# A change to a kernel

A Trainium2 kernel in raw Bass. Each change is traced through the code before it is run; then its result is given, and at the end why.

## The inputs

From the reference program:

~~~python
D_MODEL = 1024
BATCH = 1
SEQ = 512
DEPTH = 1
GLA_HEADS = 4
GLA_KEY_DIM = D_MODEL // 2
GLA_VALUE_DIM = D_MODEL
GLA_HEAD_K = GLA_KEY_DIM // GLA_HEADS
GLA_HEAD_V = GLA_VALUE_DIM // GLA_HEADS
GATE_RANK = 16
GATE_NORMALIZER = 16.0
CHUNK = 64
POOL_GROUPS = 4
POOL_WIDTH = D_MODEL // 2
POOL_GROUP_W = POOL_WIDTH // POOL_GROUPS
POOL_OUT_GROUP_W = D_MODEL // POOL_GROUPS
POOL_WINDOWS = (2, 4, 8, 16)
N_BRANCHES = 2
D_FF = -(-8 * D_MODEL // (3 * 256)) * 256
IN_WIDTH = 2 * GLA_KEY_DIM + 2 * GLA_VALUE_DIM + 2 * GATE_RANK + POOL_WIDTH + N_BRANCHES * D_MODEL
EPS = 1e-6
ATTN_HEADS = 8
ATTN_HEAD_DIM = 64
ATTN_WIDTH = ATTN_HEADS * ATTN_HEAD_DIM
DILATED_PATTERNS = ((128, 1), (512, 4), (2048, 16))
ATTN_BLOCK = 128
N_BUCKETS = 32
MAX_DISTANCE = 2048
NEG_INF = -1e30
HGRN_HEADS = 8
HGRN_KEY_DIM = 128
HGRN_VAL_DIM = 128
HGRN_FDIM = HGRN_HEADS * HGRN_KEY_DIM
HGRN_WIDTH = HGRN_HEADS * HGRN_VAL_DIM
HGRN_CHUNK = 64
_drawn_inputs = setup_inputs
def setup_inputs(seed=0):
    out = dict(first_inputs(seed))
    for name, value in second_inputs(seed + 1).items():
        if name != "x":
            out[name + "_2"] = value
    return out
def setup_inputs(seed=0):
    import zlib
    import numpy as np
    out = dict(_drawn_inputs(seed))
    spreads = {}
    factors = {'b_decay_fwd': 5.754,
     'b_decay_bwd': 5.541,
     'gla_norm': 3.584,
     'b_ada_2': 3.353,
     'norm_g_2': 2.896,
     'hgrn_onorm_g_2': 4.064,
     'hgrn_lb_2': 5.58}
    for name, (base, spread) in spreads.items():
        noise = np.random.default_rng([zlib.crc32(name.encode()), seed]).standard_normal(out[name].shape)
        drawn = base * np.exp(spread * noise) if base else spread * noise
        out[name] = __import__('jax').numpy.asarray(drawn.astype(out[name].dtype))
    for name, factor in factors.items():
        out[name] = (out[name] * factor).astype(out[name].dtype)
    return out
~~~

## The kernel

This version passes the check below. Parts that the changes do not touch are left out, as marked.

~~~python
import concourse.bass as bass
from concourse import mybir
from contextlib import ExitStack
import math
import numpy as np
P = 128
DM = 1024
# ... lines 8 to 13 stand in the diff
LR = 2 * RANK
POOL_WINDOWS = (2, 4, 8, 16)
NG = len(POOL_WINDOWS)
PAD = 8
D_FF = 2816
FT = D_FF // P
# ... lines 20 to 32 left out
C_Q, C_K, C_V, C_R = 0, 512, 1024, 2048
# ... lines 34 to 40 left out
R_NM, R_GN, R_PS, R_NF, R_BF, R_BB, R_NG2, R_ADA = 0, 8, 16, 24, 32, 36, 40, 48
R_LB0, R_LB1, R_NFIN, R_C, R_ON, R_FG = 72, 80, 88, 96, 104, 105
U_LR, U_HEAD, U_C, U_POOL, U_BR, U_OUT = 0, 1, 17, 23, 24, 28
# ... lines 44 to 59 left out
def shape_constants():
    f = np.float32
    ident = np.eye(P, dtype=f)
# ... lines 63 to 67 left out
    for lev in range(S_LEVELS):
        half = 1 << lev
# ... lines 70 to 75 left out
    for g, w in enumerate(POOL_WINDOWS):
        for c in range(PAD):
            for side, pos in ((0, c), (1, L - PAD + c)):
                lo, hi = max(pos - w // 2, 0), min(pos + w - w // 2, L)
# ... lines 80 to 94 left out
def build(nc, inp, out):
# ... lines 96 to 102 left out
    raw = at("raw", 0, [P, 2, 16 * P])
    whi = at("whi", 16, [P, 2, 16 * P], f32r)
    wlo = at("wlo", 32, [P, 2, 16 * P], f32r)
    hhi = at("hhi", 48, [P, KT, L], f32r)
    hlo = at("hlo", 64, [P, KT, L], f32r)
    xres = at("xres", 80, [P, KT, L])
    sig_ga = at("sig_ga", 80, [P, KT, L])
    S0 = 96
    ident = at("ident", S0, [P, P])
# ... lines 112 to 114 left out
    vcol = at("vcol", S0 + 1, [P, P])
# ... lines 116 to 124 left out
    xss, xrs = amax[:, 0, :], amax[:, 1, :]
# ... lines 126 to 136 left out
    xnat = at("xnat", A0 + 16, [P, TT, DM])
    grow = at("grow", A0 + 33, [KT, P])
    vrow = at("vrow", A0 + 32, [P, P])
# ... lines 140 to 143 left out
    nsq = at("nsq", A0, [P, 2, L])
# ... lines 145 to 149 left out
    wlr = at("wlr", A0 + 58, [P, KT, LR])
# ... lines 151 to 219 left out
    with ctx:
        acc = [ctx.enter_context(nc.psum_tensor(f"acc{b}", [P, L], f32)) for b in range(4)]
        M = [ctx.enter_context(nc.psum_tensor(f"mid{b}", [P, L], f32)) for b in range(4)]
# ... lines 223 to 225 left out
        s_acc_free = [sem(f"acc_free{b}") for b in range(4)]
        s_unit_in = [sem(f"unit_in{b}") for b in range(2)]
# ... lines 228 to 230 left out
        s_acc_full = sem("acc_full")
        s_x_tr = sem("x_tr")
        s_x_res = sem("x_res")
        s_x_n = sem("x_n")
        s_x_rms = sem("x_rms")
        s_x_sq = sem("x_sq")
# ... lines 237 to 325 left out
        s_n_hi = sem("n_hi")
        s_n_lo = sem("n_lo")
        s_norm_acc = sem("norm_acc")
        s_norm_hi = sem("norm_hi")
        s_norm_ht = sem("norm_ht")
        s_norm_lo = sem("norm_lo")
# ... lines 332 to 348 left out
        s_r_sig = sem("r_sig")
        s_rows_in = sem("rows_in")
        s_col_mm = sem("col_mm")
        s_cols = sem("cols")
# ... lines 353 to 355 left out
        s_unit_hi = sem("unit_hi")
        s_unit_lo = sem("unit_lo")
# ... lines 358 to 361 left out
        s_x_in = [sem(f"x_in{t}") for t in range(TT)]
# ... lines 363 to 369 left out
        s_y_act = sem("y_act")
        s_y_dve = sem("y_dve")
        s_gsq_sum = sem("gsq_sum")
        s_y_out = sem("y_out")
# ... lines 374 to 386 stand in the diff
            return M[d][:, n * DV:(n + 1) * DV] if n < 2 else M[2][:, d * DV:(d + 1) * DV]
        def cols(t, k):
            return t[:, ds(k, 1), :].rearrange("p a n -> p (a n)") if not isinstance(k, int) else t[:, k, :]
# ... lines 390 to 397 left out
        def split_hi(act, u, slot, n=16 * P, lin=None, head=False):
            act.wait_ge(s_unit_in[slot], (head_count if head else unit_count)(u, slot))
            if later(used_before(u, lin)):
                act.wait_ge(s_acc_full, used_before(u, lin))
            nc.scalar.activation(whi[:, slot, 0:n], raw[:, slot, 0:n], ACT.Copy).then_inc(s_unit_hi, 1)
        def split_lo(pool, u, slot, n=16 * P):
            pool.wait_ge(s_unit_hi, u + 1)
            nc.gpsimd.tensor_tensor(wlo[:, slot, 0:n], raw[:, slot, 0:n], whi[:, slot, 0:n].bitcast(f32),
                                    ALU.subtract).then_inc(s_unit_lo, 1)
        def unit_count(u, slot):
            if isinstance(u, int):
                return 32 * ((u + 1) // 2) if u < U_POOL else 32 * (u // 2)
            return (u - slot) * 16
# ... lines 411 to 417 stand in the diff
                h = whi[:, slot, k * ncol + j * P:k * ncol + (j + 1) * P]
                lo = wlo[:, slot, k * ncol + j * P:k * ncol + (j + 1) * P]
                nc.tensor.matmul(acc[bank][:, :], h, xh[:, k, :], start=(k == 0), stop=False)
                nc.tensor.matmul(acc[bank][:, :], h, xl[:, k, :], start=False, stop=False)
                last = nc.tensor.matmul(acc[bank][:, :], lo, xh[:, k, :], start=False, stop=(k == nk - 1))
            last.then_inc(s_acc_full, 1)
        def pe_part(bank, slot, j, k0, k1):
            for k in range(k0, k1):
                ws = slice(k * 2 * P + j * P, k * 2 * P + (j + 1) * P)
                nc.tensor.matmul(acc[bank][:, :], whi[:, slot, ws], hhi[:, k, :], start=(k == 0), stop=False)
                nc.tensor.matmul(acc[bank][:, :], whi[:, slot, ws], hlo[:, k, :], start=False, stop=False)
                last = nc.tensor.matmul(acc[bank][:, :], wlo[:, slot, ws], hhi[:, k, :], start=False,
                                        stop=(k == KT - 1))
            if k1 == KT:
                last.then_inc(s_acc_full, 1)
        def pe_values(bank, slot, pair, xh, xl):
            for t in (2 * pair, 2 * pair + 1):
                o = acc[bank][:, (t % 2) * DV:(t % 2 + 1) * DV]
                for k in range(KT):
                    h, lo = whi[:, slot, k * DV:(k + 1) * DV], wlo[:, slot, k * DV:(k + 1) * DV]
# ... lines 438 to 441 left out
            last.then_inc(s_acc_full, 1)
# ... lines 443 to 446 left out
        def TL(u0, c, per=0, i=0):
            t = first_tile(u0) + c
            if isinstance(i, int):
                t += per * i
                return t % 4, t + 1, t // 4
            return t % 4, t + 1 + i * per, t // 4 + i * (per // 4)
# ... lines 453 to 455 left out
        w_in, w_in2 = inp["w_in"][0], inp["w_in_2"][0]
# ... lines 457 to 464 left out
        def row_load(eng, name, r):
# ... lines 466 to 468 left out
            eng.dma_start(vrow[r:r + v.shape[0], :], v).then_inc(s_rows_in, 16)
        block = ctx.enter_context(nc.Block())
        @block.sync
        def _(sp):
            def load(u, slot, src, nk=KT, ncol=2 * P):
                raw_free(sp, u)
                sp.dma_start(rawk(slot, nk, ncol), src).then_inc(s_unit_in[slot], 32)
            def load_pair(u, slot, w, ca, cb):
                raw_free(sp, u)
                sp.dma_start(rawk(slot, KT, 2 * P, 0, P), kview(w, ca, P)).then_inc(s_unit_in[slot], 16)
                sp.dma_start(rawk(slot, KT, 2 * P, P, P), kview(w, cb, P)).then_inc(s_unit_in[slot], 16)
# ... lines 480 to 494 stand in the diff
            head_loads(0, 1)
            with sp.Fori(1, GLA_HEADS) as h:
                head_loads(h, h * 4 + 1)
            for j in range(2):
                load(U_C + j, j % 2, kview(w_in, C_U + j * 256, 256))
            for j in range(4):
                load(U_C + 2 + j, j % 2, kview(w_in, C_GB + j * 256, 256))
# ... lines 502 to 506 left out
            for t in range(TT):
                sp.dma_start(xnat[:, t, :], xn[t]).then_inc(s_x_in[t], 16)
# ... lines 509 to 523 left out
            def ffn_out_load(i, j):
                u, half = U_FOUT + j + i * 4, FT // 2
                raw_free(sp, u)
                src = w_fout[(j % 2) * half * P:(j % 2 + 1) * half * P, :]
                sp.dma_start(rawk(j % 2, half, P), kview(src, i * 256 + (j // 2) * P, P))\
                    .then_inc(s_unit_in[j % 2], 32)
# ... lines 530 to 549 left out
            sp.wait_ge(s_acc_full, first_tile(U_VAL) + 1)
# ... lines 551 to 565 left out
            for wide, row in ((alpha_row, alpha_dram), (gain_row, inp["final_g_2"])):
                sp.dma_start(wide[:, :], bass.AP(tensor=row.tensor, offset=0, ap=[[0, P], [1, DM]]))\
                    .then_inc(s_rows_in, 16)
# ... lines 569 to 571 left out
            for t in range(TT):
                for h, ready in ((0, s_y_act), (1, s_y_dve)):
                    sp.wait_ge(ready, t + 1)
# ... lines 575 to 578 left out
        def _(act):
            A = nc.scalar.activation
            LN_EXP = "natural_log_exp_and_others"
            act.dma_start(grow[:, :], inp["norm_mix"][0].rearrange("(r p) -> r p", p=P)).then_inc(s_first_in, 16)
            def norm_square(n, k):
                if added(n) + max(k - 1, 0) > 0:
                    act.wait_ge(s_norm_acc, added(n) + max(k - 1, 0))
                A(nsq[:, k % 2, :], xres[:, k, :], ACT.Square).then_inc(s_norm_sq, 1)
            def norm_rs(n):
# ... lines 588 to 592 left out
                A(nrs[:, :], nrs[:, :], ACT.Exp, scale=-0.5).then_inc(s_norm_rs, 1)
            def norm_hi(n):
                for k in range(KT):
                    act.wait_ge(s_norm_ht, nth(n - 1) + k + 1)
# ... lines 597 to 622 stand in the diff
            act.wait_ge(s_acc_full, full)
            A(lrT[:, :], acc[b][:, :], ACT.Copy).then_inc(s_acc_free[b], 1)
# ... lines 625 to 631 stand in the diff
            def head_evict_qk(h):
                for c, dst, sc in ((0, gq, DK ** -0.5), (1, gk, 1.0)):
                    b, full, _ = TL(U_HEAD, c, 8, h)
                    act.wait_ge(s_acc_full, full)
                    if later(h):
# ... lines 637 to 647 stand in the diff
                t = lt[:, i % 2, :]
                A(t, M[i % 4][:, :], ACT.Abs, bias=vcol[:, R_BF + i:R_BF + i + 1]).then_inc(s_la_abs, 1)
                act.wait_ge(s_la_abs, i + 1)
                A(t, t, ACT.Exp, scale=-1.0).then_inc(s_la_exp, 1)
# ... lines 652 to 657 left out
            A(small[:, 24:32], vcol[:, R_C:R_C + KT], ACT.Sigmoid).then_inc(s_csig, 1)
            def head_evict_ga(h):
                for c in range(2):
                    b, full, _ = TL(U_HEAD, 2 + c, 8, h)
                    act.wait_ge(s_acc_full, full)
                    A(cols(sig_ga, h * 2 + c), acc[b][:, :], ACT.Sigmoid).then_inc(s_acc_free[b], 1)
            def head_evict_v(h):
                for c in range(2):
                    b, full, _ = TL(U_HEAD, 4 + c, 8, h)
                    act.wait_ge(s_acc_full, full)
# ... lines 668 to 670 left out
            def head_evict_r(h):
                for c in range(2):
                    b, full, _ = TL(U_HEAD, 6 + c, 8, h)
                    act.wait_ge(s_acc_full, full)
                    if later(h):
                        act.wait_ge(s_gfin, h * 2 + 1)
                    A(gr[:, c, :], acc[b][:, :], ACT.Sigmoid).then_inc(s_r_sig, 1)
            def derive(h):
                for d in range(2):
# ... lines 680 to 685 left out
                    A(ex[:, 0, :], b, ACT.Exp, scale=1.0 / 16).then_inc(s_gex, 1)
                    A(ex[:, 1, :], b, ACT.Exp, scale=-1.0 / 16).then_inc(s_gex, 1)
                    A(gfac[:, d, 0, 1 - d::2], last[:, d::2], ACT.Exp, scale=1.0 / 16).then_inc(s_gdec, 1)
                    A(gfac[:, d, 1, d::2], last[:, 1 - d::2], ACT.Exp, scale=1.0 / 16).then_inc(s_gdec, 1)
                    act.wait_ge(s_gdf, h * 2 + d + 1)
                    A(ex[:, 2, :], ex[:, 2, :], ACT.Exp, scale=1.0 / 16).then_inc(s_gex, 1)
            def gla_kdT(g):
                for d in range(2):
                    act.wait_ge(s_kd_tr, g * 2 + d + 1)
                    A(kdT[:, d, :, :].rearrange("p t k -> p (t k)"), M[d][:, :], ACT.Copy).then_inc(s_kdT, 1)
            def gla_squares(g):
                for j in range(2):
                    act.wait_ge(s_go, g * 2 + j + 1)
                    A(ex[:, j, :], M[j][:, :], ACT.Square).then_inc(s_gsq, 1)
            def gla_sum_hi(g):
                act.wait_ge(s_gsq_sum, g * 2 + 1)
                A(exh[:, :], ex[:, 0, :], ACT.Copy).then_inc(s_gsq, 1)
            def gla_rs(g):
                nc.scalar.preload_act_table_set(LN_EXP)
                act.wait_ge(s_gsum, g + 1)
                A(ex[:, 2, :], M[2][:, :], ACT.Ln, bias=eps_col[:, :]).then_inc(s_ln, 1)
                act.wait_ge(s_ln, g + 1)
                A(ex[:, 2, :], ex[:, 2, :], ACT.Exp, scale=-0.5).then_inc(s_grs, 1)
# ... lines 709 to 717 stand in the diff
                g = h - 1
                head_split(h, 0)
                head_evict_qk(h)
                gla_kdT(g)
                head_split(h, 1)
                head_evict_ga(h)
                head_split(h, 2)
# ... lines 725 to 727 left out
                head_split(h, 3)
# ... lines 729 to 732 left out
            for j in range(2):
                split_hi(act, U_C + j + 1, (j + 1) % 2)
                for c in range(2):
                    b, full, _ = TL(U_C, 2 * j + c)
                    act.wait_ge(s_acc_full, full)
                    act.wait_ge(s_upad_zero, 1)
                    A(upad[:, 2 * j + c, PAD:PAD + L], acc[b][:, :], ACT.Copy).then_inc(s_acc_free[b], 1)
                if j == 0:
                    gla_kdT(g)
            for j in range(4):
                if j < 3:
                    split_hi(act, U_C + 3 + j, (3 + j) % 2)
                else:
                    act.wait_ge(s_pw_in, 16)
                    act.wait_ge(s_b_ready, 8)
                    A(pwhi[:, :], pwraw[:, :], ACT.Copy).then_inc(s_unit_hi, 1)
# ... lines 749 to 754 left out
                if j == 2:
                    for m in range(NG):
                        act.wait_ge(s_gfin, 2 * GLA_HEADS + 1)
                        act.wait_ge(s_pooled, m + 1)
                        A(phi[:, m, :], upad[:, m, PAD:PAD + L], ACT.Copy).then_inc(s_p_hi, 1)
                    for k in range(KT):
                        A(ohi[:, k, :], o_all[:, k, :], ACT.Copy).then_inc(s_o_hi, 1)
                for c in range(2):
                    b, full, _ = TL(U_C, 4 + 2 * j + c)
                    act.wait_ge(s_acc_full, full)
                    act.wait_ge(s_der, 6 * GLA_HEADS)
                    A(gbm[:, 2 * j + c, :], acc[b][:, :], ACT.Sigmoid).then_inc(s_acc_free[b], 1)
            for j in range(4):
                split_hi(act, U_BR + j + 1, (j + 1) % 2, lin=first_tile(U_POOL) if j == 0 else None)
                for c in range(2):
                    k = 2 * j + c
                    act.wait_ge(s_merged, k + 1)
                    A(mhi[:, k, :], sig_ga[:, k, :], ACT.Copy).then_inc(s_merge_hi, 1)
# ... lines 773 to 863 left out
            def att_exp(g):
                for m, q in enumerate(Q_ORDER):
                    n = (q + 1) * P
                    act.wait_ge(s_amax, g * TT + m + 1)
                    for a in range(2):
                        A(apr[:, a, q, 0:n], apr[:, a, q, 0:n], ACT.Exp, bias=amax[:, a, q:q + 1],
                          accum_out=aden[:, a, q:q + 1]).then_inc(s_aexp, 1)
# ... lines 871 to 1063 left out
            for t in range(TT):
# ... lines 1065 to 1073 left out
                A(ynat[:, t, 0:L], ynat[:, t, 0:L], ACT.Copy, scale=xrs[:, t:t + 1]).then_inc(s_y_act, 1)
        @block.vector
        def _(dve):
# ... lines 1077 to 1079 left out
            def dve_low(u, slot, n=16 * P):
                dve.wait_ge(s_unit_lo, u)
                dve.wait_ge(s_unit_hi, u + 1)
                V.tensor_tensor(wlo[:, slot, 0:n], raw[:, slot, 0:n], whi[:, slot, 0:n].bitcast(f32), ALU.subtract)\
                    .then_inc(s_unit_lo, 1)
# ... lines 1085 to 1097 left out
            def norm_add(n, k):
# ... lines 1099 to 1103 left out
                V.tensor_tensor(nacc[:, :], nacc[:, :], nsq[:, k % 2, :], ALU.add).then_inc(s_norm_acc, 1)
            def norm_split(n, g, rs=nrs, shift=False):
                def low(k):
                    dve.wait_ge(s_norm_hi, nth(n + 1) + k + 1)
                    h = hhi[:, k, :].bitcast(f32)
                    if shift:
                        V.scalar_tensor_tensor(hlo[:, k, :], nht[:, k % 2, :], mod[:, k:k + 1], h, ALU.add,
                                               ALU.subtract).then_inc(s_norm_lo, 1)
                    else:
                        V.tensor_tensor(hlo[:, k, :], nht[:, k % 2, :], h, ALU.subtract).then_inc(s_norm_lo, 1)
                for k in range(KT):
                    if k > 1:
                        dve.wait_ge(s_norm_lo, nth(n + 1) + k - 1)
                    V.scalar_tensor_tensor(nht[:, k % 2, :], xres[:, k, :], g(k), rs[:, :], ALU.mult, ALU.mult)\
                        .then_inc(s_norm_ht, 1)
                    if k >= 1:
                        low(k - 1)
                low(KT - 1)
            def x_square(t):
                dve.wait_ge(s_x_in[t], 16)
                V.tensor_tensor_reduce(out=nht[:, :, :].rearrange("p a n -> p (a n)"), in0=xnat[:, t, :],
                                       in1=xnat[:, t, :], scale=1.0, scalar=0.0, op0=ALU.mult, op1=ALU.add,
                                       accum_out=xss[:, t:t + 1]).then_inc(s_x_sq, 1)
# ... lines 1127 to 1144 stand in the diff
            dve.wait_ge(s_cols, 2)
            for i in range(8):
                dve.wait_ge(s_la_abs, i + 1)
                m = M[i % 4]
                V.tensor_scalar(m[:, :], m[:, :], vcol[:, R_BF + i:R_BF + i + 1], 0.0, ALU.add, ALU.min)\
# ... lines 1150 to 1152 left out
                V.tensor_tensor(m[:, :], m[:, :], lt[:, i % 2, :], ALU.subtract).then_inc(s_la, 1)
# ... lines 1154 to 1157 left out
            dve.wait_ge(s_cols, 2)
# ... lines 1159 to 1161 left out
            V.tensor_tensor(lbt[:, 3, :], lb0, lbt[:, 2, :], ALU.subtract).then_inc(s_lb, 1)
            V.tensor_tensor(lbt[:, 4, :], lb1, lbt[:, 2, :], ALU.subtract).then_inc(s_lb, 1)
            dve.wait_ge(s_csig, 1)
            V.tensor_tensor(silu_c, vcol[:, R_C:R_C + KT], small[:, 24:32], ALU.mult).then_inc(s_silu_c, 1)
# ... lines 1166 to 1174 left out
            def gla_derive(h):
                dve.wait_ge(*moved(U_HEAD, 0, 8, h))
                dve.wait_ge(*moved(U_HEAD, 1, 8, h))
# ... lines 1178 to 1192 left out
                for d in range(2):
# ... lines 1194 to 1196 left out
                    for out, src, c, done in ((qi, qe, 0, h * 6 + 3 * d + 1), (kf, kd, 1, h * 6 + 3 * d + 3)):
                        dve.wait_ge(s_der, done)
# ... lines 1199 to 1482 left out
            def hg_factors(g):
# ... lines 1484 to 1497 left out
                for lev in range(LEVELS):
                    half = 1 << lev
# ... lines 1500 to 1512 left out
                for lev in range(LEVELS):
                    half = 1 << lev
# ... lines 1515 to 1523 left out
            def hg_mask(g):
                for n in range(1, S_LEVELS + 1):
                    half = 1 << (n - 1)
# ... lines 1527 to 1589 left out
            for k in range(KT):
                dve.wait_ge(s_ob_hi, k + 1)
                V.tensor_tensor(nlo[:, k, :], ob[:, k, :], nhi[:, k, :].bitcast(f32), ALU.subtract)\
                    .then_inc(s_ob_lo, 1)
            for k in range(KT):
                b, full, _ = TL(U_BA, k)
                dve.wait_ge(s_acc_full, full)
                dve.wait_ge(*moved(U_HG, 2, 4, k))
                V.tensor_tensor(sga[:, k, :], sga[:, k, :], acc[b][:, :], ALU.mult).then_inc(s_acc_free[b], 1)
            for k in range(KT):
                b, full, free = TL(U_BB, k)
                dve.wait_ge(s_acc_full, full)
                dve.wait_ge(*moved(U_G2, k))
                V.tensor_tensor(sgb[:, k, :], sgb[:, k, :], acc[b][:, :], ALU.mult).then_inc(s_acc_free[b], 1)
# ... lines 1604 to 1610 stand in the diff
            dve.wait_ge(s_xm_nat, KT)
            def z_tile(h, t):
                b, full, free = TL(U_OUT2, h * TT + t)
                z, cs = ynat[:, t, h * L:(h + 1) * L], slice(h * L, (h + 1) * L)
                dve.wait_ge(s_acc_full, full)
# ... lines 1616 to 1629 left out
            V.tensor_scalar(xss, aden[:, 0, :], 1.0 / DM, EPS, ALU.mult, ALU.add).then_inc(s_norm_rs, 1)
# ... lines 1631 to 1634 left out
            y_second(TT - 1)
        @block.gpsimd
        def _(pool):
            nc.gpsimd.memset(vrow[:, :], 0.0).then_inc(s_pool_prep, 1)
# ... lines 1639 to 1644 stand in the diff
            for c in range(3):
                pool.dma_start(wup[c * LR:c * LR + RANK, 0, :], inp["w_decay_up_fwd"][0]).then_inc(s_wup_in, 16)
                pool.dma_start(wup[c * LR + RANK:(c + 1) * LR, 1, :], inp["w_decay_up_bwd"][0]).then_inc(s_wup_in, 16)
            pool.dma_start(mask_src[:, :, :], inp["masks"]).then_inc(s_mask_src, 16)
# ... lines 1649 to 1651 left out
            pool.wait_ge(s_wup_in, 6 * 16)
            nc.gpsimd.tensor_copy(wup3[:, :, :], wup[:, :, :]).then_inc(s_pool_prep, 1)
            pool.wait_ge(s_pool_prep, 4)
            lows = slice(2 * LR, 3 * LR)
# ... lines 1656 to 1662 stand in the diff
            with pool.Fori(0, GLA_HEADS) as i:
                split_lo(pool, i * 4 + 3, 0)
                split_lo(pool, i * 4 + 4, 1)
                split_lo(pool, i * 4 + 5, 0)
                pool.wait_ge(s_unit_lo, i * 4 + 7)
            for u in range(GLA_HEADS * 4 + 3, U_POOL):
                split_lo(pool, u, 1 - u % 2)
            pool.wait_ge(s_unit_hi, U_POOL + 1)
            nc.gpsimd.tensor_tensor(pwlo[:, :], pwraw[:, :], pwhi[:, :].bitcast(f32), ALU.subtract)\
                .then_inc(s_unit_lo, 1)
            def unit_pairs(start, end, n=16 * P):
                with pool.Fori(0, (end - start) // 2) as i:
                    split_lo(pool, i * 2 + start, 0, n)
                    split_lo(pool, i * 2 + start + 1, 1, n)
            unit_pairs(U_BR, U_FIN + 2)
            split_lo(pool, U_FIN + 2, 0)
            pool.wait_ge(s_unit_lo, U_FOUT + 2)
            unit_pairs(U_FOUT + 2, U_VAL, FT // 2 * P)
            split_lo(pool, U_VAL, 0)
            pool.wait_ge(s_unit_lo, U_VAL + 2)
            unit_pairs(U_VAL + 2, U_HG + 2)
            with pool.Fori(0, H_HEADS) as i:
                split_lo(pool, i * 2 + (U_HG + 2), 0)
                pool.wait_ge(s_unit_lo, i * 2 + (U_HG + 4))
            unit_pairs(U_G2 + 2, U_END)
        @block.tensor
        def _(pe):
# ... lines 1690 to 1695 left out
            def unit_as_ready(u0, slot, ready, base, per=2, xh=hhi, xl=hlo, nk=KT):
# ... lines 1697 to 1699 left out
                for k in range(nk):
                    pe.wait_ge(ready, base + k + 1)
                    for j, (b, free) in enumerate(banks):
# ... lines 1703 to 1708 left out
                        if k == nk - 1:
                            last.then_inc(s_acc_full, 1)
            def units(u0, n, xh=hhi, xl=hlo, nk=KT, ncol=2 * P, ready=None, base=0):
                per = ncol // P
                for m in range(n):
                    pe.wait_ge(s_unit_lo, u0 + m + 1)
# ... lines 1715 to 1719 left out
            def keep_clock(bank, n):
                for _ in range(n):
                    mm(bank[:, L - P:], ident[:, :], ident[:, :], start=True, stop=True, skip_group_check=True)
            def norm_mean(n):
# ... lines 1724 to 1726 left out
                if n == 1:
# ... lines 1728 to 1730 left out
                    keep_clock(M[0], 6)
                    pe.wait_ge(s_mid_sq, KT)
                    mm(M[1][:, :], mean_dm[:, :], fsg[:, 1, :], start=False, stop=True).then_inc(s_mid_sum, 1)
                    pe.wait_ge(s_norm_sq, nth(1) + KT)
                    mm(M[3][:, :], mean_dm[:, :], nsq[:, 0, :], start=False, stop=True).then_inc(s_norm_sum, 1)
                    keep_clock(M[0], 10)
# ... lines 1737 to 1782 stand in the diff
            mm(M[2][0:A_HEADS, 0:BW - L], relb[0:N_BUCKETS + 1, :], hot[:, L:BW], start=True, stop=True)\
                .then_inc(s_bias_mm, 1)
            def head_tiles(h, c, j):
                tile(U_HEAD, c, c // 2 % 2, j, 8, h)
            def decay(i):
                if i == 1:
                    pe.wait_ge(s_cols, 2)
                if i == 2:
                    pe.wait_ge(s_bias_row, 2)
                if i > 3:
# ... lines 1793 to 1810 stand in the diff
                    if d == 0:
                        pe.wait_ge(s_gfin, g * 2 + 1)
                        pe.wait_ge(s_b_ready, 8)
                    for t in range(TT):
                        for c in range(2):
                            cs = slice(t * P + c * CHUNK, t * P + (c + 1) * CHUNK)
                            mm(M[2 + d][c * CHUNK:(c + 1) * CHUNK, cs], ke[:, d, cs], qe[:, d, cs], start=True,
                               stop=True, skip_group_check=True)
                for t in range(TT):
                    for d in range(2):
                        near = slice(t * P + d * CHUNK, t * P + (d + 1) * CHUNK)
                        far = slice(t * P + (1 - d) * CHUNK, t * P + (2 - d) * CHUNK)
                        last = mm(M[2 + d][d * CHUNK:(d + 1) * CHUNK, far], kd[:, d, near], qe[:, d, far], start=True,
                                  stop=True, skip_group_check=True)
# ... lines 1825 to 1832 left out
            def gla_kv(g):
                pe.wait_ge(s_kdT, g * 2 + 2)
                pe.wait_ge(*moved(U_HEAD, 4, 8, g))
                pe.wait_ge(*moved(U_HEAD, 5, 8, g))
                for d in range(2):
                    for n in range(2):
                        t = n if d == 0 else TT - 1 - n
                        last = mm(state_bank(d, n), kdT[:, d, t, :], gv[:, t, :], start=True, stop=True,
                                  skip_group_check=True)
                    last.then_inc(s_kv, 1)
                pe.wait_ge(s_gmask, g * 3 + 3)
                for d in range(2):
                    t = 2 - d
                    last = mm(state_bank(d, 2), kdT[:, d, t, :], gv[:, t, :], start=True, stop=True,
                              skip_group_check=True)
                last.then_inc(s_kv, 1)
            def gla_out(g):
                pe.wait_ge(s_gst, g * 6 + 6)
                for j in range(2):
                    js = slice(j * P, (j + 1) * P)
                    for t in range(TT):
                        mm(M[j][:, t * P:(t + 1) * P], gv[:, t, js], ga_sc[:, t, :], start=(t == 0), stop=False,
                           skip_group_check=True)
# ... lines 1856 to 1871 left out
            def head_iteration(h, gla):
                g = h - 1
                if gla:
                    pe.wait_ge(s_unit_lo, h * 4 + U_HEAD + 1)
# ... lines 1876 to 1878 left out
                pe.wait_ge(s_unit_lo, h * 4 + U_HEAD + 2)
                if gla:
                    b, _, free = TL(U_HEAD, 2, 8, h)
# ... lines 1882 to 1885 left out
                else:
                    head_tiles(h, 2, 0)
                    decay(4)
                    decay(5)
# ... lines 1890 to 1902 stand in the diff
                if gla:
                    gla_sum(g)
                head_tiles(h, 7, 1)
            head_iteration(0, False)
# ... lines 1907 to 1909 left out
            pe.wait_ge(s_unit_lo, U_C + 1)
# ... lines 1911 to 1913 left out
            pe.wait_ge(s_unit_lo, U_C + 1 + 1)
# ... lines 1915 to 1921 left out
            for m in range(2, 6):
                pe.wait_ge(s_unit_lo, U_C + m + 1)
# ... lines 1924 to 1929 left out
            pe.wait_ge(s_unit_lo, U_POOL + 1)
            for gr_ in range(NG):
                pe.wait_ge(s_p_lo, gr_ + 1)
                for j in range(2):
# ... lines 1934 to 1939 left out
                    mm(acc[b][:, :], pwlo[:, ws], phi[:, gr_, :], start=False, stop=True)\
                        .then_inc(s_acc_full, 1)
            pe.wait_ge(s_o_lo, KT)
            units(U_BR, 4, ohi, olo)
            for t in range(TT):
                pe.wait_ge(s_x_in[t], 32)
            pe.wait_ge(s_gfin, 2 * GLA_HEADS + 1)
            for m in range(4):
                for k in (2 * m, 2 * m + 1):
# ... lines 1949 to 1953 left out
                    last.then_inc(s_x_tr, 1)
                units(U_OUT + m, 1, mhi, mlo, ready=s_merge_lo if m == 0 else None)
            def ada_tile(n, slot):
                pe.wait_ge(s_ada_sum, n + 1)
                mm(M[2][:, ds(n, 1)], ada[:, slot, 0, :], one_col[:, :], start=True, stop=True,
                   skip_group_check=True).then_inc(s_ada_used, 1)
# ... lines 1960 to 1975 left out
            def ffn_out(i, j):
                half = FT // 2
# ... lines 1978 to 2079 left out
            def right_halves(t, lev):
                half = 1 << lev
# ... lines 2082 to 2087 left out
            def hg_levels(g, levels):
# ... lines 2089 to 2091 left out
                for n in levels:
# ... lines 2093 to 2096 left out
                    half = 1 << max(n - 1, 0)
                    for t in range(TT):
                        if n == 0:
                            for c in range(0, P, STRIP):
                                cs = slice(t * P + c, t * P + c + STRIP)
                                last = mm(M[2][c:c + STRIP, cs], hk[:, cs], hq[:, cs], start=True, stop=True,
                                          skip_group_check=True)
                        elif n <= S_LEVELS:
                            out = M[3][:, (n - 1) * 64 + t * 16:(n - 1) * 64 + (t + 1) * 16]
                            for c in range(0, P, STRIP):
                                cs = slice(t * P + c, t * P + c + STRIP)
                                last = mm(out[c:c + STRIP, :].rearrange("p (b c) -> p b c", c=half), hw[:, n - 1, cs],
                                          right_halves(hw[:, n - 1, cs], n - 1), start=True, stop=True,
                                          skip_group_check=True)
# ... lines 2111 to 2124 left out
            def hg_out(g):
# ... lines 2126 to 2128 left out
                for t in range(TT):
                    mm(M[2][:, t * P:(t + 1) * P], hval[:, g, t, :], hsc[:, t, :], start=(t == 0), stop=False,
                       skip_group_check=True)
# ... lines 2132 to 2139 left out
            def hg_iteration(g, u0=None):
# ... lines 2141 to 2144 left out
                pe.wait_ge(s_unit_lo, u + 1)
                tile(base, 0, 0, 0, 4, h)
                tile(base, 1, 0, 1, 4, h)
                pe.wait_ge(s_unit_lo, u + 2)
# ... lines 2149 to 2164 left out
            pe.wait_ge(s_unit_lo, U_G2 + 3)
# ... lines 2166 to 2171 left out
            def mid_transposes(k):
# ... lines 2173 to 2176 left out
                for t in range(TT):
                    last = nc.tensor.transpose(M[k % 4][:, t * P:(t + 1) * P], xres[:, k, t * P:(t + 1) * P],
                                               ident[:, :])
                last.then_inc(s_x_tr, 1)
            for m in range(4):
                if m == 0:
                    pe.wait_ge(s_ob_lo, KT)
                units(U_BB + m, 1, nhi, nlo)
                mid_transposes(2 * m)
                mid_transposes(2 * m + 1)
# ... lines 2187 to 2193 stand in the diff
                        pe.wait_ge(s_acc_free[b], free)
                    ts = slice(t * P, (t + 1) * P)
                    for k in range(KT // 2):
                        kk, ws = a * KT // 2 + k, slice(k * L, (k + 1) * L)
                        mm(acc[b][:, :], hhi[:, kk, ts], whi[:, a, ws], start=(kk == 0), stop=False)
                        mm(acc[b][:, :], hhi[:, kk, ts], wlo[:, a, ws], start=False, stop=False)
                        last = mm(acc[b][:, :], hlo[:, kk, ts], whi[:, a, ws], start=False, stop=(kk == KT - 1))
                    if a == 1:
                        last.then_inc(s_acc_full, 1)
# ... lines 2203 to 2226 left out
~~~

## The check

Each version is built for the chip and then run in the instruction-level simulator with its race detector on. The run must end, and the outputs must be finite and agree with the reference within bounds. A version can fail by a data race, a semaphore race, a deadlock, NaN or inf, wrong values, a read of memory that it has not written, or a refusal by the build. The simulator fills memory that was never written with NaN and refuses most reads of bytes that still belong to an earlier tile. The race detector takes semaphore waits and drains, with what follows from them, as order. Queue order serves between TensorE's matmuls and transposes, except in the row-tile case below; on another engine it does not order a compute instruction's write after an earlier compute instruction's read, whatever the distance. It also counts as data races, when nothing orders them, two engines on one PSUM bank and 32-partition quadrant, reads included; two matmuls from different row tiles of one tiling mode into one bank and quadrant; and two Pool instructions in which different Q7 cores both read or both write the same 16 partitions, the cores being counted from each operand's start partition. A wait on an engine's compute instruction covers its earlier compute instructions. Most reads of SBUF or PSUM bytes last written under another tensor's name are refused, padding included.

## Change 1, to the kernel above

~~~diff
--- before.py
+++ after.py
@@ -8,6 +8,7 @@
 L = 512
 KT = DM // P
 TT = L // P
+HALF = L // 2
 GLA_HEADS, DK, DV, CHUNK = 4, 128, 256, 64
 NCH = L // CHUNK
 RANK = 16
@@ -374,13 +375,15 @@
         def later(n):
             return not isinstance(n, int) or n > 0
         def x_rms_done(t):
-            return (3, 5, 8, 10)[t]
+            return (3, 5, 8, 11)[t]
         def nth(n):
             return n * KT
         def added(n):
             return n * KT - (n == 2)
-        def x_bank(k):
-            return acc[k] if k < 4 else M[k - 4]
+        def half_bank(half, k):
+            b = k // 4 * 2 + k % 2
+            bank = M[b] if half == 0 else (acc[0], acc[3], M[0], M[1])[b]
+            return bank[:, k // 2 % 2 * HALF:(k // 2 % 2 + 1) * HALF]
         def score_bank(q, a):
             return {3: (a, 0), 2: (2 + a, 0), 0: (2 + a, 3 * P), 1: (a, 0)}[q]
         def state_bank(d, n):
@@ -411,7 +414,7 @@
         def head_count(u, slot):
             return unit_count(u, slot) if isinstance(u, int) else (u + 1 - slot) * 16
         def raw_free(sp, u):
-            if later(u - 1):
+            if later(u - 2):
                 sp.wait_ge(s_unit_lo, u - 1)
         def pe_tile(bank, slot, j, nk, ncol, xh, xl):
             for k in range(nk):
@@ -480,15 +483,18 @@
             xn = inp["x"][0].rearrange("(t p) d -> t p d", p=P)
             sp.dma_start(ident[:, :], inp["ident"]).then_inc(s_first_in, 16)
             for t in range(TT):
+                if t == TT // 2:
+                    load_pair(1, 0, w_in, C_Q, C_K)
                 sp.dma_start(xnat[:, t, :], xn[t]).then_inc(s_x_in[t], 16)
             sp.dma_start(wlr[:, :, :], kview(w_in, C_LR, LR)).then_inc(s_lr_in, 16)
             sp.dma_start(lr_sum[:, :], inp["strip_sum"]).then_inc(s_lr_in, 16)
             def head_loads(h, u):
-                load_pair(u, 0, w_in, C_Q + h * DK, C_K + h * DK)
                 if isinstance(u, int):
                     sp.wait_ge(s_pool_prep, 3)
                     for name, r in ROWS:
                         row_load(sp, name, r)
+                else:
+                    load_pair(u, 0, w_in, C_Q + h * DK, C_K + h * DK)
                 load(u + 1, 1, kview(w_in, C_GA + h * 256, 256))
                 load(u + 2, 0, kview(w_in, C_V + h * DV, 256))
                 load(u + 3, 1, kview(w_in, C_R + h * DV, 256))
@@ -597,26 +603,39 @@
                     A(hhi[:, k, :], nht[:, k % 2, :], ACT.Identity, bias=mod[:, k:k + 1]).then_inc(s_norm_hi, 1)
             nc.scalar.preload_act_table_set(LN_EXP)
             act.wait_ge(s_consts, 1)
-            for t in range(TT):
-                if t % 2 == 0:
-                    act.wait_ge(s_x_in[t], 16)
-                    A(nsq[:, :, :].rearrange("p a n -> p (a n)"), xnat[:, t, :], ACT.Square,
-                      accum_out=xss[:, t:t + 1]).then_inc(s_x_rms, 1)
-                    act.wait_ge(s_x_rms, x_rms_done(t) - 2)
-                else:
-                    act.wait_ge(s_x_sq, t // 2 + 1)
+            def x_square(t):
+                act.wait_ge(s_x_in[t], 16)
+                A(nsq[:, :, :].rearrange("p a n -> p (a n)"), xnat[:, t, :], ACT.Square,
+                  accum_out=xss[:, t:t + 1]).then_inc(s_x_rms, 1)
+                act.wait_ge(s_x_rms, x_rms_done(t) - 2)
+            def x_rs(t):
                 A(xrs[:, t:t + 1], xss[:, t:t + 1], ACT.Ln, bias=eps_col[:, :], scale=1.0 / DM).then_inc(s_x_rms, 1)
                 act.wait_ge(s_x_rms, x_rms_done(t) - 1)
                 A(xrs[:, t:t + 1], xrs[:, t:t + 1], ACT.Exp, scale=-0.5).then_inc(s_x_rms, 1)
-                if t == 0:
-                    act.wait_ge(s_col_mm, 1)
-                    A(vcol[:, R_NM:R_NM + KT], M[0][:, 0:KT], ACT.Copy).then_inc(s_cols, 1)
+            def half_hi(half, k, done, low):
+                act.wait_ge(s_x_tr, half * (KT // 2) + k // 4 * 2 + k % 2 + 1)
+                if k % 4 > 1:
+                    act.wait_ge(low, k - 1)
+                A(hhi[:, k, half * HALF:(half + 1) * HALF], half_bank(half, k), ACT.Identity,
+                  scale=vcol[:, R_NM + k:R_NM + k + 1]).then_inc(done, 1)
+            x_square(0)
+            x_rs(0)
+            act.wait_ge(s_col_mm, 1)
+            A(vcol[:, R_NM:R_NM + KT], M[3][:, 0:KT], ACT.Copy).then_inc(s_cols, 1)
+            act.wait_ge(s_x_sq, 1)
+            x_rs(1)
             act.wait_ge(s_cols, 1)
+            for k in range(KT // 2):
+                half_hi(0, k, s_n_hi, s_n_lo)
+            for t in range(TT // 2, TT):
+                x_square(t)
+                x_rs(t)
+            for k in range(KT // 2, KT):
+                half_hi(0, k, s_n_hi, s_n_lo)
             for k in range(KT):
-                act.wait_ge(s_x_tr, k + 1)
-                A(hhi[:, k, :], x_bank(k)[:, :], ACT.Identity, scale=vcol[:, R_NM + k:R_NM + k + 1])\
-                    .then_inc(s_norm_hi, 1)
-            split_hi(act, 1, 0)
+                half_hi(1, k, s_norm_hi, s_norm_lo)
+            act.wait_ge(s_unit_hi, 2)
+            split_hi(act, 2, 1)
             act.wait_ge(s_col_mm, 2)
             A(vcol[:, KT:P], acc[3][:, KT:P], ACT.Copy).then_inc(s_cols, 1)
             b, full, _ = TL(U_LR, 0)
@@ -625,7 +644,6 @@
             act.wait_ge(s_bias_mm, 2)
             A(brow[:, 0:L], M[3][0:A_HEADS, :], ACT.Copy).then_inc(s_bias_row, 1)
             A(brow[:, L:BW], M[2][0:A_HEADS, 0:BW - L], ACT.Copy).then_inc(s_bias_row, 1)
-            split_hi(act, 2, 1)
             act.wait_ge(s_lr3, 1)
             A(lr3[:, :], M[0][:, :], ACT.Copy).then_inc(s_lr3, 1)
             act.wait_ge(s_cols, 2)
@@ -637,11 +655,17 @@
                         act.wait_ge(s_der, h * 6)
                     A(dst[:, :], acc[b][:, :], ACT.Copy, scale=sc).then_inc(s_acc_free[b], 1)
             for i in range(8):
-                if i == 4:
+                if i == 1:
+                    split_hi(act, 3, 0)
+                if i == 2:
                     head_evict_qk(0)
-                    split_hi(act, 3, 0)
-                if i == 7:
+                if i == 5:
                     split_hi(act, 4, 1)
+                if i == 6:
+                    for c in range(2):
+                        b, full, _ = TL(U_HEAD, 2 + c)
+                        act.wait_ge(s_acc_full, full)
+                        A(sig_ga[:, c, :], acc[b][:, :], ACT.Copy).then_inc(s_acc_free[b], 1)
                 act.wait_ge(s_up_mm, i + 1)
                 if i > 1:
                     act.wait_ge(s_la, 2 * i - 2)
@@ -709,9 +733,12 @@
             def head_split(h, j):
                 v = U_HEAD + 1 + j
                 split_hi(act, v + h * 4, (v + 1) % 2, lin=first_tile(v - 1) + h * 8, head=True)
-            head_evict_ga(0)
+            head_split(0, 3)
+            for c in range(2):
+                b, _, free = TL(U_HEAD, 2 + c)
+                act.wait_ge(s_acc_free[b], free + 1)
+                A(sig_ga[:, c, :], sig_ga[:, c, :], ACT.Sigmoid)
             head_evict_v(0)
-            head_split(0, 3)
             head_evict_r(0)
             derive(0)
             with act.Fori(1, GLA_HEADS) as h:
@@ -1127,18 +1154,23 @@
             def x_normalise(t):
                 dve.wait_ge(s_x_rms, x_rms_done(t))
                 V.tensor_scalar(xnat[:, t, :], xnat[:, t, :], xrs[:, t:t + 1], None, ALU.mult).then_inc(s_x_n, 1)
+            def half_lo(half, k, ready, done):
+                dve.wait_ge(ready, k + 1)
+                hs = slice(half * HALF, (half + 1) * HALF)
+                V.scalar_tensor_tensor(hlo[:, k, hs], half_bank(half, k), vcol[:, R_NM + k:R_NM + k + 1],
+                                       hhi[:, k, hs].bitcast(f32), ALU.mult, ALU.subtract).then_inc(done, 1)
             x_square(1)
             x_normalise(0)
             x_normalise(1)
-            dve.wait_ge(s_x_sq, 1)
-            x_square(3)
+            dve.wait_ge(s_cols, 1)
+            for k in range(KT // 2):
+                half_lo(0, k, s_n_hi, s_n_lo)
             x_normalise(2)
             x_normalise(3)
-            dve.wait_ge(s_cols, 1)
+            for k in range(KT // 2, KT):
+                half_lo(0, k, s_n_hi, s_n_lo)
             for k in range(KT):
-                dve.wait_ge(s_norm_hi, k + 1)
-                V.scalar_tensor_tensor(hlo[:, k, :], x_bank(k)[:, :], vcol[:, R_NM + k:R_NM + k + 1],
-                                       hhi[:, k, :].bitcast(f32), ALU.mult, ALU.subtract).then_inc(s_norm_lo, 1)
+                half_lo(1, k, s_norm_hi, s_norm_lo)
             dve.wait_ge(s_lr3, 2)
             V.tensor_tensor(lr3[LR:2 * LR, :], M[0][LR:2 * LR, :], lr3[LR:2 * LR, :].bitcast(f32), ALU.subtract)\
                 .then_inc(s_lr3, 1)
@@ -1604,7 +1636,7 @@
                 dve.wait_ge(s_acc_free[b], free + 1)
                 dve.wait_ge(*moved(U_BA, k))
                 V.tensor_tensor(sgb[:, k, :], sgb[:, k, :], sga[:, k, :], ALU.add).then_inc(s_merge2, 1)
-                dve.wait_ge(s_n_hi, k + 1)
+                dve.wait_ge(s_n_hi, KT + k + 1)
                 V.tensor_tensor(hlo[:, k, :], sgb[:, k, :], hhi[:, k, :].bitcast(f32), ALU.subtract)\
                     .then_inc(s_n_lo, 1)
             dve.wait_ge(s_rows_in, 12 * 16 + 32)
@@ -1639,6 +1671,9 @@
             nc.gpsimd.memset(wup[:, :, :], 0.0).then_inc(s_pool_prep, 1)
             nc.gpsimd.memset(relb[:, :], 1.0).then_inc(s_pool_prep, 1)
             pool.wait_ge(s_pool_prep, 3)
+            pool.wait_ge(s_unit_in[0], 32)
+            nc.gpsimd.tensor_copy(whi[:, 0, :], raw[:, 0, :]).then_inc(s_unit_hi, 1)
+            split_lo(pool, 1, 0)
             pool.wait_ge(s_x_in[TT - 1], 16)
             pool.dma_start(relb[0:N_BUCKETS, :], inp["rel_bias_2"]).then_inc(s_bias_src, 16)
             pool.dma_start(hot[:, :], inp["hot"]).then_inc(s_bias_src, 16)
@@ -1656,7 +1691,6 @@
             nc.gpsimd.tensor_tensor(wup3[lows, :, :], wup[lows, :, :], wup3[lows, :, :].bitcast(f32), ALU.subtract)\
                 .then_inc(s_pool_prep, 1)
             pool.wait_ge(s_pool_prep, 5)
-            split_lo(pool, 1, 0)
             split_lo(pool, 2, 1)
             pool.wait_ge(s_mask_src, 16)
             nc.gpsimd.tensor_copy(masks[:, :, :], mask_src[:, :, :]).then_inc(s_masks, 1)
@@ -1737,46 +1771,64 @@
                 else:
                     mm(M[3][:, :], mean_dm[:, :], nacc[:, :], start=True, stop=True).then_inc(s_norm_sum, 1)
             pe.wait_ge(s_first_in, 32)
-            nc.tensor.transpose(M[0][:, 0:KT], grow[:, :], ident[0:KT, 0:KT]).then_inc(s_col_mm, 1)
-            for t in range(TT):
-                keep_clock(x_bank(KT - 1), (17, 0, 5, 0)[t])
+            nc.tensor.transpose(M[3][:, 0:KT], grow[:, :], ident[0:KT, 0:KT]).then_inc(s_col_mm, 1)
+            b_q, _, _ = TL(U_HEAD, 0)
+            b_k, _, _ = TL(U_HEAD, 1)
+            b_lr, _, _ = TL(U_LR, 0)
+            def x_transposes(t):
                 pe.wait_ge(s_x_n, t + 1)
                 for k in range(KT):
-                    if t == 0 and k == 4:
+                    if t == 0 and k == 5:
                         pe.wait_ge(s_cols, 1)
-                    last = nc.tensor.transpose(x_bank(k)[:, t * P:(t + 1) * P], xnat[:, t, k * P:(k + 1) * P],
-                                               ident[:, :])
-                    if t == TT - 1:
+                    if t == 2 and k == 4:
+                        pe.wait_ge(s_n_lo, 4)
+                    last = nc.tensor.transpose(half_bank(t // 2, k)[:, t % 2 * P:(t % 2 + 1) * P],
+                                               xnat[:, t, k * P:(k + 1) * P], ident[:, :])
+                    if t % 2 and k % 4 > 1:
                         last.then_inc(s_x_tr, 1)
+            def first_hi(half, k0, k1):
+                hs = slice(half * HALF, (half + 1) * HALF)
+                for k in range(k0, k1):
+                    pe.wait_ge(s_norm_lo if half else s_n_lo, k + 1)
+                    for bank, j in ((b_q, 0), (b_k, 1)):
+                        h = whi[:, 0, k * 2 * P + j * P:k * 2 * P + (j + 1) * P]
+                        mm(acc[bank][:, hs], h, hhi[:, k, hs], start=(half == 0 and k == 0), stop=False,
+                           skip_group_check=True)
+                        mm(acc[bank][:, hs], h, hlo[:, k, hs], start=False, stop=False, skip_group_check=True)
+            def first_lo(half):
+                hs = slice(half * HALF, (half + 1) * HALF)
+                for bank, j in ((b_q, 0), (b_k, 1)):
+                    for k in range(KT):
+                        lo = wlo[:, 0, k * 2 * P + j * P:k * 2 * P + (j + 1) * P]
+                        last = mm(acc[bank][:, hs], lo, hhi[:, k, hs], start=False, stop=(k == KT - 1),
+                                  skip_group_check=True)
+                    if half:
+                        last.then_inc(s_acc_full, 1)
+            keep_clock(acc[b_lr], 17)
+            x_transposes(0)
+            x_transposes(1)
+            keep_clock(acc[b_lr], 4)
+            pe.wait_ge(s_unit_hi, U_HEAD + 1)
+            first_hi(0, 0, KT // 2)
+            keep_clock(acc[b_lr], 6)
+            x_transposes(2)
+            x_transposes(3)
+            first_hi(0, KT // 2, KT)
+            pe.wait_ge(s_unit_lo, U_HEAD + 1)
+            first_lo(0)
+            first_hi(1, 0, KT // 2)
             pe.wait_ge(s_lr_in, 32)
-            b, _, _ = TL(U_LR, 0)
             strips = P // LR
-            pe.wait_ge(s_norm_lo, 1)
-            keep_clock(acc[b], 8)
             for m in range(KT // strips):
                 pe.wait_ge(s_norm_lo, (m + 1) * strips)
                 for h in (hhi, hlo):
                     for c in range(strips):
                         k = m * strips + c
-                        last = mm(acc[b][c * LR:(c + 1) * LR, :], wlr[:, k, :], h[:, k, :].bitcast(f32),
+                        last = mm(acc[b_lr][c * LR:(c + 1) * LR, :], wlr[:, k, :], h[:, k, :].bitcast(f32),
                                   start=(m == 0 and h is hhi), stop=(m == 1 and h is hlo), skip_group_check=True)
-                if m == 0:
-                    pe.wait_ge(s_rows_in, 12 * 16)
-                    nc.tensor.transpose(acc[3][:, 0:P], vrow[:, :], ident[:, :]).then_inc(s_col_mm, 1)
-                if m == 1:
-                    last.then_inc(s_acc_full, 1)
-            def first_hi(bank, j):
-                for k in range(KT):
-                    h = whi[:, 0, k * 2 * P + j * P:k * 2 * P + (j + 1) * P]
-                    mm(acc[bank][:, :], h, hhi[:, k, :], start=(k == 0), stop=False)
-                    mm(acc[bank][:, :], h, hlo[:, k, :], start=False, stop=False)
-            def first_lo(bank, j):
-                for k in range(KT):
-                    lo = wlo[:, 0, k * 2 * P + j * P:k * 2 * P + (j + 1) * P]
-                    last = mm(acc[bank][:, :], lo, hhi[:, k, :], start=False, stop=(k == KT - 1))
-                last.then_inc(s_acc_full, 1)
-            b_q, _, _ = TL(U_HEAD, 0)
-            b_k, _, _ = TL(U_HEAD, 1)
+            last.then_inc(s_acc_full, 1)
+            pe.wait_ge(s_rows_in, 12 * 16)
+            nc.tensor.transpose(acc[3][:, 0:P], vrow[:, :], ident[:, :]).then_inc(s_col_mm, 1)
             pe.wait_ge(s_bias_src, 32)
             mm(M[3][0:A_HEADS, :], relb[0:N_BUCKETS + 1, :], hot[:, 0:L], start=True, stop=True)\
                 .then_inc(s_bias_mm, 1)
@@ -1793,18 +1845,14 @@
                     pe.wait_ge(s_b_ready, i - 3)
                 mm(M[i % 4][:, :], wup3[:, i // 4, (i % 4) * P:(i % 4 + 1) * P], lr3[:, :], start=True, stop=True)\
                     .then_inc(s_up_mm, 1)
-            pe.wait_ge(s_unit_hi, U_HEAD + 1)
-            first_hi(b_q, 0)
+            first_hi(1, KT // 2, KT)
             pe.wait_ge(*moved(U_LR, 0))
             mm(M[0][:, :], lr_sum[:, :], lrT[:, :], start=True, stop=True).then_inc(s_lr3, 1)
-            first_hi(b_k, 1)
+            first_lo(1)
             pe.wait_ge(s_pool_prep, 5)
             pe.wait_ge(s_lr3, 3)
             for i in range(4):
                 decay(i)
-            pe.wait_ge(s_unit_lo, U_HEAD + 1)
-            first_lo(b_q, 0)
-            first_lo(b_k, 1)
             def gla_scores(g):
                 for d in range(2):
                     pe.wait_ge(s_der, g * 6 + 3 * d + 3)
@@ -1890,13 +1938,14 @@
                 head_tiles(h, 3, 1)
                 if not gla:
                     decay(6)
-                    decay(7)
                 if gla:
                     gla_kv(g)
                 pe.wait_ge(s_unit_lo, h * 4 + U_HEAD + 3)
                 head_values(h, 0)
                 if gla:
                     gla_out(g)
+                else:
+                    decay(7)
                 head_values(h, 1)
                 pe.wait_ge(s_unit_lo, h * 4 + U_HEAD + 4)
                 head_tiles(h, 6, 0)
@@ -2187,7 +2236,7 @@
             def out_part(h, a):
                 pe.wait_ge(s_unit_lo, U_OUT2 + 2 * h + a + 1)
                 if h == 0:
-                    pe.wait_ge(s_n_lo, (a + 1) * KT // 2)
+                    pe.wait_ge(s_n_lo, KT + (a + 1) * KT // 2)
                 for t in range(TT):
                     b, _, free = TL(U_OUT2, h * TT + t)
                     if a == 0:
~~~

### Trace

1. Hunks in order.
- `HALF = 256`.
- `x_rms_done(3)` becomes 11. `x_bank` becomes `half_bank` over M[0..3], then acc[0], acc[3], M[0], M[1].
- `raw_free`: `later(u - 2)`.
- SP: unit 1's `load_pair` moves between the x loads.
- ACT: the x statistics and `hhi` in halves; unit 1's split leaves ACT; `split_hi(2)` earlier; units 3 and 4 split at i=1 and 5; q/k evicted at i=2; `sig_ga` copied raw at i=6 with its Sigmoid later; `head_split(0, 3)` earlier.
- DVE: `half_lo`; later `s_n_hi` wait shifted by KT.
- Pool: makes `whi` slot 0 and `wlo` slot 0 of unit 1 early.
- PE: half transposes, q/k products in halves, LR and vcol transposes reordered, `decay(7)` later, `s_n_lo` wait shifted by KT.

2. Statistics. t=0: square 1, Ln 2, Exp 3. t=1: DVE squares (`s_x_sq` 1), Ln 4, Exp 5. t=2: 6, 7, 8. t=3: 9, 10, 11. The waits `done - 2` and `done - 1` are 1/2, -/4, 6/7, 9/10, each on the preceding increment. `x_rs(1)` uses only `done - 1` = 4. The second and third squares rewrite `nsq`, but `s_x_rms` 1 and 6 were already waited on. This agrees with `(3, 5, 8, 11)`.

3. Banks of half 0. k=0,2 go to M[0], columns 0 and 256; k=1,3 to M[1]; 4,6 to M[2]; 5,7 to M[3]. `s_x_tr` rises at t=1 for k=2,3,6,7 and at t=3 likewise, 8 in all. `half_hi` waits `half*4 + k//4*2 + k%2 + 1`: k=0 and 2 need 1 (k=2 done), k=1 and 3 need 2, k=4 and 6 need 3, k=7 needs 4. Matmuls complete in program order by the Trainium skill's TensorE page, so each count means that both columns of the bank are written.

4. Can ACT and DVE meet in one bank? ACT k=2 reads M[0]; `wait_ge(low, k - 1)` = 1 says DVE finished k=0. ACT k=3 waits 2, k=6 waits 5 (DVE k=4 done), k=7 waits 6. ACT k=1 beside DVE k=0 is M[1] beside M[0]. DVE k waits `ready >= k + 1`, after ACT's own read. The half 1 banks repeat the pairing with `s_norm_lo`. Closed.

5. Can PE meet a reader? The gain column goes to M[3][:, 0:8]; k=5 is the first x transpose into M[3], and `if t == 0 and k == 5` waits `s_cols` 1, after ACT's copy. At t=2, k=0..3 write acc[0] and acc[3], unread so far; k=4 enters M[0] after `s_n_lo` 4, which covers both readers of k=0..3. The `keep_clock` calls write acc[0] before any transpose there, on the same queue and with full-height operands.

6. Accumulators. The old code put the vcol transpose in `acc[3]`, and `TL` counts from LR: LR is tile 0 (acc[0], full 1), q tile 1 (acc[1], 2), k tile 2 (acc[2], 3). q/k use `start=(half == 0 and k == 0)` on columns 0:256, which clears the bank's bits; half 1 then finds clear bits in columns 256:512 and overwrites at its first product. The Trainium skill's PSUM page gives this idiom for disjoint columns. Nothing else writes acc[1] or acc[2] meanwhile. Each half gets hi·hi, hi·lo and lo·hi over all eight k. `acc_full` increments come as LR, q, k: `first_lo(0)` increments nothing.

7. Reuse of acc[0] and acc[3]. LR m=0 waits `s_norm_lo` 4: half 1's k=0..3, all the users of those two banks, are read. The vcol transpose into acc[3] follows `s_norm_lo` 8. The bias matmuls into M[3] and M[2] follow `first_hi(0, 4, 8)` (`s_n_lo` 8); lr3 into M[0] follows `first_hi(1, 4, 8)` (`s_norm_lo` 8), and decay 1 into M[1] comes after that.

8. Unit 1 on Pool. SP's `load_pair(1, 0)` has no wait and gives `s_unit_in[0]` 32; Pool waits for 32, copies all 2048 columns of slot 0 into f32r `whi`, then `split_lo` waits `s_unit_hi` 2. Is 2 reachable? The copy gives one. The old code also waited for 2 on PE with one printed increment before it (ACT's unit 1) unless unit 2's came, and the `u + 1` numbering on every later unit needs an increment for unit 0. That increment is not on a printed line. It is not in ACT's or SP's printed prefix; DVE's and PE's prefixes are partly left out. Only if it sat in Pool's three omitted lines after `mask_src` would the early `split_lo` block itself; nothing printed shows that.

9. Counts on `s_unit_hi` and `s_unit_lo`. ACT's `wait_ge(s_unit_hi, 2)` puts unit 1's increment before unit 2's, so `>= 3` cannot be met out of turn. `raw_free` drops only u=2's wait; slot 1 has no earlier user. Unit 3 still waits `s_unit_lo` 2, unit 1's low part, which also follows the copy from raw.

10. Does `split_hi(2, 1)` before the vcol copy stall? It needs at most LR's tile (`acc_full` 1) and unit 2's load. LR needs `s_norm_lo` 8, whose ACT work is already issued; SP reaches `load(2)` after the row loads, which need `s_pool_prep` 3, given before Pool's new wait. No cycle.

11. The decay loop. i=1: unit 3 needs q/k done (`acc_full` 3), from `first_lo(1)`, which PE issues before `decay(0)`; lr3's input comes from ACT's earlier `lrT`. i=2 evicts q/k. i=5: unit 4 needs ga's tiles (`acc_full` 5); PE issues decay 4 and 5 before the end of those tiles at the latest, needing `s_b_ready` 1 and 2; five trips are then done on ACT. i=6: tiles 3 and 4 (acc[3], acc[0]; full 4, 5) are copied. i=7 needs decay 7, now behind `head_values(h, 0)`: that needs unit 3's low part (ACT i=1) and acc[1] (freed at i=2). No wait points back to trip 7. DVE's `s_b_ready` lines are left out.

12. `head_split(0, 3)` makes unit 5 in slot 0 after both value tiles (`acc_full` 7). These use acc[1] and acc[2], already freed, so moving it before `head_evict_v` makes no cycle.

13. The second Sigmoid on `sig_ga` has no increment; ACT waits `s_acc_free[3]` 1 and `[0]` 2, its own copies. Could a reader rely on `acc_free`, already raised by the raw copy? The merge lines are left out, but head 0's `s_r_sig` and later `s_o_hi` come from ACT after the Sigmoid, and a wait on an engine's compute instruction covers its earlier compute instructions; the merge follows the GLA outputs in the data flow.

14. Reused semaphores. `s_n_hi` and `s_n_lo` gain 8 each in the opening; both printed later uses add KT. `s_norm_hi` and `s_norm_lo` still end at 8, so `nth(1)` holds. `s_x_tr` stays 8.

15. Operands. `half_lo` has one PSUM tensor and one SBUF tensor; the Pool copy is SBUF only; each `half_bank` is 256 columns, within one bank. `decay(7)` keeps its M[3] guard, `s_b_ready` 4.

16. Forecast: a pass. The riskiest new access is half 1's transposes into M[0] and M[1], closed by `pe.wait_ge(s_n_lo, 4)`. The remaining doubt is unit 0's unseen increment, which would give a hang if Pool issued it later, and unseen waits on `s_n_hi` or `s_n_lo`.

Verdict before the run: it passes the check (chance of passing: 75 in 100).

### Result

The version passed the check. It also gave the right result on a Trainium2 chip.

## Why change 1 passed

A near version failed with a data race:

~~~text
PsumBankConflict: PSUM bank conflict (core 0): DVE READ(mid0) and the earlier Activation READ(mid0) both use PSUM bank 4, partitions 0-31, and nothing orders them: the earlier instruction is Activation instruction #9 and engine DVE is only synchronized with Activation instructions through #8.
Prior Instruction I-553 : ACT Activation wait:S[x_tr]>=1 out=[dt.float32r@hhi_52_set+512:[[4096, 128], [1, 256]]] in=[dt.float32@mid0_set+256:[[512, 128], [1, 256]], 0, dt.float32@vcol_60_set+1:[[128, 128], [1, 1]], 0] func=ActivationFunctionType.Identity  update:S[n_hi]++1
[cut]
~~~

From that version to this one (the hunks that bear on the fault; one other is left out):

~~~diff
--- before.py
+++ after.py
@@ -382,6 +382,7 @@
             return n * KT - (n == 2)
         def half_bank(half, k):
-            bank = M[k // 2] if half == 0 else (acc[0], acc[3], M[0], M[1])[k // 2]
-            return bank[:, k % 2 * HALF:(k % 2 + 1) * HALF]
+            b = k // 4 * 2 + k % 2
+            bank = M[b] if half == 0 else (acc[0], acc[3], M[0], M[1])[b]
+            return bank[:, k // 2 % 2 * HALF:(k // 2 % 2 + 1) * HALF]
         def score_bank(q, a):
             return {3: (a, 0), 2: (2 + a, 0), 0: (2 + a, 3 * P), 1: (a, 0)}[q]
@@ -612,6 +613,8 @@
                 act.wait_ge(s_x_rms, x_rms_done(t) - 1)
                 A(xrs[:, t:t + 1], xrs[:, t:t + 1], ACT.Exp, scale=-0.5).then_inc(s_x_rms, 1)
-            def half_hi(half, k, done):
-                act.wait_ge(s_x_tr, half * (KT // 2) + k // 2 + 1)
+            def half_hi(half, k, done, low):
+                act.wait_ge(s_x_tr, half * (KT // 2) + k // 4 * 2 + k % 2 + 1)
+                if k % 4 > 1:
+                    act.wait_ge(low, k - 1)
                 A(hhi[:, k, half * HALF:(half + 1) * HALF], half_bank(half, k), ACT.Identity,
                   scale=vcol[:, R_NM + k:R_NM + k + 1]).then_inc(done, 1)
@@ -624,12 +627,12 @@
             act.wait_ge(s_cols, 1)
             for k in range(KT // 2):
-                half_hi(0, k, s_n_hi)
+                half_hi(0, k, s_n_hi, s_n_lo)
             for t in range(TT // 2, TT):
                 x_square(t)
                 x_rs(t)
             for k in range(KT // 2, KT):
-                half_hi(0, k, s_n_hi)
+                half_hi(0, k, s_n_hi, s_n_lo)
             for k in range(KT):
-                half_hi(1, k, s_norm_hi)
+                half_hi(1, k, s_norm_hi, s_norm_lo)
             act.wait_ge(s_unit_hi, 2)
             split_hi(act, 2, 1)
@@ -1776,11 +1779,11 @@
                 pe.wait_ge(s_x_n, t + 1)
                 for k in range(KT):
-                    if t == 0 and k == 6:
+                    if t == 0 and k == 5:
                         pe.wait_ge(s_cols, 1)
-                    if t >= 2 and k >= 4:
-                        pe.wait_ge(s_n_lo, k // 2 * 2 - 2)
+                    if t == 2 and k == 4:
+                        pe.wait_ge(s_n_lo, 4)
                     last = nc.tensor.transpose(half_bank(t // 2, k)[:, t % 2 * P:(t % 2 + 1) * P],
                                                xnat[:, t, k * P:(k + 1) * P], ident[:, :])
-                    if t % 2 and k % 2:
+                    if t % 2 and k % 4 > 1:
                         last.then_inc(s_x_tr, 1)
             def first_hi(half, k0, k1):
~~~

The tightest place is the opening, where ACT's `half_hi` and DVE's `half_lo` both read each PSUM half. DVE k starts once ACT k is done (`ready, k + 1`), so ACT is then already free to run k+1.

`b = k // 4 * 2 + k % 2` puts neighbouring k in different banks: 0 and 2 in M[0], 1 and 3 in M[1]. ACT k=1 beside DVE k=0 is therefore M[1] beside M[0]. The second half of a bank is read by ACT only after `act.wait_ge(low, k - 1)`: k=2 waits 1 (DVE k=0 done), k=3 waits 2, k=6 waits 5, k=7 waits 6.

The near version had `M[k // 2]`, with k=0 and k=1 both in M[0], and no wait on `low`. Its message shows ACT reading mid0 at +256 with `vcol` at +1, which is k=1. DVE reads mid0 while synchronised only through instruction #8, most likely ACT's k=0, so its read is likely k=0.

The rule is that two engines may not be on one bank and quadrant unordered, reads included. The task's check and the message state it, and the Trainium skill's PSUM page measures the same error for a ScalarE read against a VectorE read.

The new mapping also moves `s_x_tr` to `k % 4 > 1`, and PE waits `s_n_lo` 4 before k=4 re-enters M[0].

The trace in hindsight. The forecast was right. Step 4 decided it: it names the pair that failed in the near version and closes it with the bank parity and the `low` waits. Steps 3 and 5 close the matching PE side. 

Step 16 ranks the transposes into M[0] and M[1] as riskiest; the near version broke at step 4's place instead.

Step 8 rested on an unseen increment for unit 0, step 10 on the unprinted `used_before`, steps 11 and 13 on left-out DVE and merge lines. The result settles that the count of 2 is reached and that no unseen wait on `s_n_hi` or `s_n_lo` was broken.

To carry over. When two engines read the same PSUM tiles one step apart and tiles are packed two to a bank, check which bank the leader reads while the follower is one index behind, and that a wait on the follower precedes the leader's return to that bank.
